# A change to a kernel

A Trainium2 kernel in raw Bass. Each change is traced through the code before it is run; then its result is given, and at the end why.

## The inputs

From the reference program:

~~~python
D_MODEL = 1024
BATCH = 1
SEQ = 512
DEPTH = 4
CHUNK = 64
N_MIXERS = 3
RMS_EPS = 1e-6
ROPE_THETA = 500000.0
NEG_INF = -1e30
D_FF = 4 * D_MODEL
MLA_HEADS = 8
MLA_NOPE = 128
MLA_ROPE = 64
MLA_V = 128
MLA_Q_LORA = 384
MLA_KV_LORA = 256
Q_BLOCK = 128
LRU_WIDTH = D_MODEL
LRU_BLOCKS = 8
LRU_BLOCK = LRU_WIDTH // LRU_BLOCKS
CONV_WIDTH = 4
LRU_C = 8.0
SWA_Q_HEADS = 16
SWA_KV_HEADS = 4
SWA_HEAD_DIM = D_MODEL // SWA_Q_HEADS
SWA_ROT_DIM = SWA_HEAD_DIM // 4
SWA_WINDOW = 128
SWA_WIN_CHUNKS = SWA_WINDOW // CHUNK
N_MLA_LAYERS = (DEPTH + 2) // 3
N_LRU_LAYERS = (DEPTH + 1) // 3
N_SWA_LAYERS = DEPTH // 3
kernel_name = 'hybrid_mla_rglru_swa_chunk_causal'
~~~

The reference program's inputs, by name, type and shape:

~~~text
x: float32 [1, 512, 1024]
positions: int32 [1, 512]
norm_mix: float32 [4, 1024]
norm_mlp: float32 [4, 1024]
norm_final: float32 [1024]
mla_w_in: float32 [2, 1024, 704]
mla_q_norm: float32 [2, 384]
mla_kv_norm: float32 [2, 256]
mla_w_uq: float32 [2, 384, 1536]
mla_w_ukv: float32 [2, 256, 2048]
mla_w_o: float32 [2, 1024, 1024]
lru_w_in: float32 [1, 1024, 2048]
lru_conv_w: float32 [1, 4, 1024]
lru_conv_b: float32 [1, 1024]
lru_w_rgate: float32 [1, 8, 128, 128]
lru_b_rgate: float32 [1, 1024]
lru_w_igate: float32 [1, 8, 128, 128]
lru_b_igate: float32 [1, 1024]
lru_lambda: float32 [1, 1024]
lru_w_out: float32 [1, 1024, 1024]
swa_w_in: float32 [1, 1024, 1536]
swa_b_in: float32 [1, 1536]
swa_sinks: float32 [1, 16]
swa_w_o: float32 [1, 1024, 1024]
swa_b_o: float32 [1, 1024]
mlp_w1: float32 [4, 1024, 4096]
mlp_w2: float32 [4, 4096, 1024]
~~~

## The kernel

This version passes the check below. Parts that the changes do not touch are left out, as marked.

~~~python
from contextlib import ExitStack
import numpy as np
import concourse.bass as bass
from concourse import mybir
ALU = mybir.AluOpType
ACT = mybir.ActivationFunctionType
AX = mybir.AxisListType
F32 = mybir.dt.float32
F32R = mybir.dt.float32r
I32 = mybir.dt.int32
P = 128
D = 1024
T = 512
KC = D // P
# ... lines 15 to 17 left out
NEG = -1e30
CHUNK = 64
# ... lines 20 to 22 left out
NOPE = 128
ROPE = 64
VD = 128
# ... lines 26 to 29 left out
QB = T // P
SW_H = 16
SW_G = 4
SW_D = 64
SLOTS = 4
UNIT = 3 * 2 * (NOPE + ROPE)
PAIR = 2 * T
SLICE = 1024
SLICES = F // SLICE
SLICE_UNITS = 16
ARENA = 12816
# ... lines 41 to 47 stand in the diff
                  ("q_norm", 2 * 3), ("kv_norm", 2 * 2), ("conv_w", 4 * 8), ("conv_b", 8),
                  ("b_rgate", 8), ("b_igate", 8), ("lambda", 8), ("swa_b_qk", 10), ("swa_b_o", 8)):
    COLS[_name] = _at
    _at += _n
# ... lines 52 to 58 stand in the diff
NCONST = C_PICK + 2 * 128
def rope_constants():
    c = np.zeros((P, NCONST), np.float32)
    c[:, C_IDENT:C_IDENT + P] = np.eye(P)
    for n, (rows, rot) in enumerate(((ROPE, ROPE), (SW_D, SW_D // 4))):
        half = rot // 2
        e = (-np.arange(half, dtype=np.float32) / np.float32(half)).astype(np.float64)
        freq = np.power(500000.0, e).astype(np.float32)
        for p in range(P):
            r = p % rows
            if r < rot:
                other = p + half if r < half else p - half
                c[other, C_PERM + n * P + p] = 1.0
                c[p, C_SIGN + n] = -TURN if r < half else TURN
            if p % 32 < half:
                c[p, C_FREQ + n] = freq[p % 32]
# ... lines 75 to 83 stand in the diff
    left = (10 ** 49 << 199) // pi
    parts = []
    for bits in (14, 26, 38, 50):
# ... lines 87 to 91 left out
def weight_units():
    u = []
    def mlp(i):
        for s in range(SLICES):
            for g in range(2):
                u.extend(("w1", i, s, g, kp, PAIR) for kp in range(4))
            for g in range(2):
                u.extend(("w2", i, s, g, kp, PAIR) for kp in range(4))
    def square(name, j, groups, first=0):
        for g in range(groups):
            u.extend((name, j, first + g, kp, PAIR) for kp in range(4))
# ... lines 103 to 105 left out
        for half in range(2):
# ... lines 107 to 134 left out
    def at(self, name, more=0):
        v = self.n.get(name, 0) + more
        assert self.turn is None or v > 0, (name, v)
        return v if self.turn is None else self.turn * PER_TURN[name] + v
    def add(self, name, k=1):
        self.n[name] = self.n.get(name, 0) + k
    def now(self, name):
        return self.n.get(name, 0)
    def begin(self, turn):
        self.turn, self.before = turn, dict(self.n)
# ... lines 145 to 153 left out
def trunk(nc, A):
# ... lines 155 to 157 left out
    with ExitStack() as ctx:
        def sb(name, shape, dt=F32):
            return ctx.enter_context(nc.sbuf_tensor(name, shape, dt))
        def sem(name):
            return ctx.enter_context(nc.semaphore(name))
        psum = ctx.enter_context(nc.psum_tensor("psum", [P, 4 * PAIR], F32))
# ... lines 164 to 172 left out
        rstd, rstd2 = sb("rstd", [P, T]), sb("rstd2", [P, T])
        cos, sin = sb("cos", [P, T]), sb("sin", [P, T])
        const = sb("const_sb", [P, NCONST])
# ... lines 176 to 179 left out
        def cut(*sizes):
            out, at = {}, 0
            for name, n in sizes:
                out[name] = arena[:, at:at + n]
                at += n
            assert at <= ARENA, at
            return out
        mlp_m = cut(("relu", 2 * PAIR), ("scaled", 2 * PAIR))
        mla_m = cut(("qn", 4 * T), ("qr", 2 * T), ("kn", 4 * T), ("kr", T), ("v", 4 * T), ("rq", T), ("rkv", T),
                    ("pt", ATT), ("p", 2 * ATT))
        lru_m = cut(("xc", 8 * T), ("rit01", 6 * T), ("rit23", 6 * T), ("gate0", 4 * T + 16))
        rit = [[lru_m["rit01" if n < 2 else "rit23"][:, (3 * (n % 2) + w) * T:(3 * (n % 2) + w + 1) * T]
                for w in range(3)] for n in range(4)]
# ... lines 193 to 200 stand in the diff
        sp4, spm8 = small[:, 72:80], small[:, 80:88]
        var4, root4, rstd4, step4, token_scale = (small[:, 97 + 4 * n:101 + 4 * n] for n in range(5))
        rstd2_4 = small[:, 64:68]
        diag = var
        late_squares = [arena[:, (KC + n) * T:(KC + n + 1) * T] for n in range(4)]
        ident = const[:, C_IDENT:C_IDENT + P]
        def col(name, k=0, n=1):
            return cols[:, COLS[name] + k:COLS[name] + k + n]
        def chunk(t, k, n=1):
            return t[:, k * T:(k + n) * T]
        def area(a):
            return psum[:, a * PAIR:(a + 1) * PAIR]
        def bank(a, b=0):
            return psum[:, a * PAIR + b * T:a * PAIR + (b + 1) * T]
        def twice(t):
            return t.unsqueeze(1).to_broadcast([P, 2, T])
        def two(t):
            return t.rearrange("p (a n) -> p a n", a=2)
# ... lines 219 to 228 left out
        psum_done = sem("psum_done")
        area_free = [sem(f"area_free{a}") for a in range(5)]
# ... lines 231 to 243 left out
        vec_step = sem("vec_step")
        act_step = sem("act_step")
        turns_ready = sem("turns_ready")
# ... lines 247 to 253 stand in the diff
        gate_done = sem("gate_done")
        lam_exp = sem("lam_exp")
        softplus = sem("softplus")
# ... lines 257 to 269 left out
        HI = [chunk(h_hi, k) for k in range(KC)]
        LO = [chunk(h_lo, k) for k in range(KC)]
        UHI = [chunk(u_hi, k) for k in range(KC)]
        ULO = [chunk(u_lo, k) for k in range(KC)]
# ... lines 274 to 283 left out
        jobs = {}
# ... lines 285 to 289 left out
        def _(sp):
            c = Counts()
            def source(u, turn):
                kind = u[0]
                rows = "(a p) n -> p a n"
# ... lines 295 to 308 left out
            def load(u, turn=None):
# ... lines 310 to 317 left out
                elif u[0] == "mla_in_tail":
# ... lines 319 to 321 left out
                    sp.dma_start(to[:, :, 0:192], src).then_inc(w_loaded[slot], 16)
                    sp.dma_start(to[:, :, 192:256], src[:, :, 128:192]).then_inc(w_loaded[slot], 16)
                elif u[0] == "mla_uq":
                    to = to.rearrange("p (a n) -> p a n", a=3)
                    for hh in range(2):
# ... lines 327 to 331 left out
                        sp.dma_start(to[:, :, at:at + ROPE], src[:, :, NOPE:]).then_inc(w_loaded[slot], 16)
                else:
                    src = source(u, turn)
                    sp.dma_start(to.rearrange("p (a n) -> p a n", n=src.shape[2]), src).then_inc(w_loaded[slot], 16)
                c.add("unit")
            sp.dma_start(cols[:, :], A["cols"]).then_inc(cols_loaded, 16)
            for p in range(4):
# ... lines 339 to 341 left out
                if p == 1:
                    for part in (slice(0, C_FREQ), slice(C_PICK, NCONST)):
                        sp.dma_start(const[:, part], A["const"][:, part]).then_inc(const_loaded, 16)
            for n, (kind, i) in enumerate(PHASES):
                start = starts[n]
                if kind == "swa":
                    sp.dma_start(swa_m["bv"], A["swa_bv"].partition_broadcast(P)).then_inc(extra_loaded, 16)
                    sp.dma_start(swa_m["sinks"], A["swa_sinks"].partition_broadcast(P)).then_inc(extra_loaded, 16)
# ... lines 350 to 370 left out
        def _(pe):
            c = Counts()
            def claim(a):
                need(pe, area_free[a], c.at(f"area{a}"))
                c.add(f"area{a}")
# ... lines 376 to 478 left out
            def mla(j):
# ... lines 480 to 496 left out
                def queries(areas):
# ... lines 498 to 508 left out
                    for k in range(3):
                        mm = product(bank(areas[1]), (wh[:, k, 2 * NOPE:], wl[:, k, 2 * NOPE:]),
# ... lines 511 to 513 left out
                def keys(a):
# ... lines 515 to 517 left out
                    for hh in range(2):
                        for k in range(2):
                            mm = product(bank(a, hh), (wh[:, k, hh, 0:NOPE], wl[:, k, hh, 0:NOPE]),
# ... lines 521 to 523 left out
                def values(a):
                    claim(a)
                    wh, wl = (w.rearrange("p (k h n) -> p k h n", k=2, h=2) for w in unit())
                    for t in range(QB):
                        at = slice(t * P, (t + 1) * P)
                        out = area(a)[:, t * 256:(t + 1) * 256].rearrange("p (h n) -> p h n", h=2)
                        for k in range(2):
                            mm = product(out, (UHI[3 + k][:, at], ULO[3 + k][:, at]),
# ... lines 532 to 542 left out
                def scores(i):
                    rows = slice(ROPE * (i % 2), ROPE * (i % 2) + ROPE)
                    for a, blocks in ((0, (3, 2)), (1, (1, 0))):
                        claim(a)
                        for b in blocks:
                            keys_n = P * (b + 1)
                            at = S_OFF[b] - (0 if a == 0 else 896)
                            out = area(a)[:, at:at + keys_n]
                            q_at = slice(b * P, (b + 1) * P)
                            nc.tensor.matmul(out, chunk(qn, i)[:, q_at], chunk(kn, i)[:, 0:keys_n],
                                             start=True, stop=False)
                            mm = nc.tensor.matmul(out, chunk(qr, i // 2)[rows, q_at], kr[rows, 0:keys_n],
                                                  start=False, stop=True)
                        mm.then_inc(psum_done, 1)
                        c.add("psum_done")
                def transposes(i):
                    c.add("p")
                    pe.wait_ge(p_ready, c.now("p"))
                    p = mla_m["p"][:, (i % 2) * ATT:(i % 2 + 1) * ATT]
                    for a, tiles in ((2, (0, 1)), (3, (2, 3))):
                        claim(a)
                        for j in tiles:
                            for b in range(j, QB):
                                at = T_OFF[j] + P * (b - j) - (0 if a == 2 else 896)
                                mm = nc.tensor.transpose(area(a)[:, at:at + P],
                                                         p[:, S_OFF[b] + P * j:S_OFF[b] + P * (j + 1)], ident)
                        mm.then_inc(psum_done, 1)
                        c.add("psum_done")
                def weighted(i):
                    pe.wait_ge(area_free[2], c.at("area2"))
                    pe.wait_ge(area_free[3], c.at("area3"))
                    claim(4)
                    for jt in range(QB):
                        n = T - P * jt
                        mm = nc.tensor.matmul(bank(3, 1)[:, P * jt:T], v[:, jt * T + i * VD:jt * T + (i + 1) * VD],
                                              mla_m["pt"][:, T_OFF[jt]:T_OFF[jt] + n],
                                              start=jt == 0, stop=jt == QB - 1, skip_group_check=True)
                    mm.then_inc(psum_done, 1)
# ... lines 581 to 589 left out
                pe.wait_ge(area_free[1], c.at("area1"))
                for half in range(2):
# ... lines 592 to 602 left out
                    if half == 1:
                        pe.wait_ge(area_free[4], c.at("area4"))
# ... lines 605 to 608 left out
                    pe.wait_ge(area_free[3], c.at("area3"))
                    attention(half)
                base = c.now("area4") - (H - 1)
                for g in range(2):
                    def heads(kp):
                        pe.wait_ge(area_free[4], base + 2 * kp + 2)
# ... lines 615 to 617 left out
            def lru():
# ... lines 619 to 624 left out
                def gates(half):
                    next_unit_ready()
                    wh, wl = unit()
                    for n in range(4):
# ... lines 629 to 631 left out
                        for b in range(2):
                            at = slice(b * T + n * P, b * T + (n + 1) * P)
                            mm = product(bank(n % 2, b), (wh[:, at], wl[:, at]), (UHI[k], ULO[k]), True, True)
                        if n < 3:
                            mm.then_inc(psum_done, 1)
                            c.add("psum_done")
                    mm.then_inc(unit_done, 1)
                    c.add("tensor_unit")
                jobs["gates", 0], jobs["gates", 1] = c.now("area0"), c.now("area1")
                gates(0)
                square_group((2, 3), HI, LO, anything)
                jobs["gate", 0] = c.now("area2"), c.now("area3")
                gates(1)
                square_group((2, 3), HI, LO, anything)
                jobs["gate", 1] = c.now("area2"), c.now("area3")
                down(0)
                down(1)
            def swa():
                def swaps(a, p):
                    def run():
                        pe.wait_ge(biased, 2 if p == 4 else 2 * p + 4)
                        claim(a)
                        for b in range(2):
                            mm = swap_rows(bank(a, b), 1, chunk(swa_m["q"], 2 * p + b) if p < 4
                                           else chunk(swa_m["p"], b))
                        mm.then_inc(psum_done, 1)
                        c.add("psum_done")
                    return run
# ... lines 660 to 666 stand in the diff
                    h_chunks(kp)
                    next_unit_ready()
                    wh, wl = unit()
                    for kk in range(2):
                        k = 2 * kp + kk
                        for m in range(2):
                            at = slice(kk * T + m * P, kk * T + (m + 1) * P)
                            mm = product(bank(0, m), (wh[:, at], wl[:, at]), (HI[k], LO[k]), k == 0, k == KC - 1)
                        for t in range(QB):
                            tok = slice(t * P, (t + 1) * P)
                            at = slice(kk * T + 256, kk * T + 512)
                            mm = product(area(1)[:, t * 256:(t + 1) * 256], (HI[k][:, tok], LO[k][:, tok]),
                                         (wh[:, at], wl[:, at]), k == 0 and t % 2 == 0, k == KC - 1, skip=True)
                    mm.then_inc(unit_done, 1)
                    c.add("tensor_unit")
                c.add("h", 8)
                spread(2)
                square_group((3, 2), HI, LO, anything, {2: swaps(0, 4)})
# ... lines 685 to 737 stand in the diff
                    if i >= 2:
                        weighted(i - 2)
                    if i >= 1:
                        transposes(i - 1)
# ... lines 742 to 748 stand in the diff
                    square_group((0, 1) if g == 0 else (2, 3), UHI, ULO, heads if g == 0 else anything,
                                 {1: last_but_one, 2: lambda: weighted(KC - 1)} if g == 0 else None)
            pe.wait_ge(ones_set, 1)
            for kind, i in PHASES:
# ... lines 753 to 760 left out
                else:
                    claim(2)
                    before = 8 * (len(PHASES) - 1) + 5 * sum(k == "mla" for k, _ in PHASES)
                    for n, source in enumerate([ssq] + late_squares):
# ... lines 765 to 768 left out
                        for t in range(QB):
                            mm = nc.tensor.matmul(bank(2)[:, t:t + 1], source[:, t * P:(t + 1) * P], ones[:, 0:1],
                                                  start=n == 0 and t == 0, stop=n == len(late_squares),
                                                  skip_group_check=True)
                    mm.then_inc(psum_done, 1)
# ... lines 774 to 777 left out
        def _(dve):
            c = Counts()
            def link(ins):
                ins.then_inc(vec_step, 1)
                c.add("vec_step")
                dve.wait_ge(vec_step, c.now("vec_step"))
            def free(ins, a):
                ins.then_inc(area_free[a], 1)
                c.add(f"area{a}")
            def exact(t):
                return t.bitcast(F32)
            def split(n):
                for _ in range(n):
                    if c.now("unit") == len(units):
                        return
                    at = c.now("unit") % SLOTS * UNIT
                    to = slice(at, at + units[c.now("unit")][-1])
                    dve.wait_ge(w_hi_done, c.at("unit", 1))
                    nc.vector.tensor_tensor(w_lo[:, to], w_raw[:, to], exact(w_hi[:, to]), ALU.subtract
                                            ).then_inc(w_ready, 1)
                    c.add("unit")
            def sum_ready():
                c.add("psum_done")
                dve.wait_ge(psum_done, c.at("psum_done"))
# ... lines 802 to 827 left out
            def norm_columns(out, a, n, inner=False, scale=1.0):
# ... lines 829 to 834 left out
                dve.wait_ge(area_free[a], c.at(f"area{a}"))
# ... lines 836 to 842 left out
                nc.vector.tensor_tensor(diag[:, :].rearrange("p (b n) -> p b n", b=QB),
                                        ident.unsqueeze(1).to_broadcast([P, QB, P]),
                                        out.unsqueeze(2).to_broadcast([P, QB, P]), ALU.mult).then_inc(diag_ready, 1)
                if not inner:
                    link(nc.vector.tensor_tensor(rstd2_4, rstd4, rstd4, ALU.mult))
            def spread_in(to, a=2):
                sum_ready()
                free(nc.vector.tensor_copy(to, bank(a)), a)
                dve.wait_ge(area_free[a], c.at(f"area{a}"))
# ... lines 852 to 1012 left out
                            free(nc.vector.tensor_copy(mla_m["pt"][:, 896:ATT], area(3)[:, 0:384]), 3)
# ... lines 1014 to 1069 left out
            def lru(gain):
# ... lines 1071 to 1075 left out
                for n in range(4):
                    ins = nc.vector.memset(pads[n][:, 0:3], 0.0)
                link(ins)
                def fill_pads(g):
                    for k in range(4 * g, 4 * g + 4):
# ... lines 1081 to 1089 left out
                        ins = nc.vector.tensor_tensor(pads[k % 4][:, 3:], bank(a, k % 2), rstd[:, :], ALU.mult)
# ... lines 1091 to 1093 left out
                def conv(k):
                    pad, out = pads[k % 4], chunk(m["xc"], k)
                    dve.wait_ge(tap_done, k + 1)
                    for w in range(1, 4):
                        ins = nc.vector.scalar_tensor_tensor(out=out, in0=pad[:, w:w + T], scalar=col("conv_w", 8 * w + k),
# ... lines 1099 to 1101 left out
                    ins.then_inc(xc_done, 1)
# ... lines 1103 to 1114 left out
                def decay(k):
                    r, i, t = rit[k % 4]
                    dve.wait_ge(decay_in, k + 1)
                    ins = nc.vector.scalar_tensor_tensor(out=r, in0=r, scalar=1.0, in1=t, op0=ALU.add, op1=ALU.mult)
                    ins.then_inc(decay_used, 1)
# ... lines 1120 to 1196 left out
                y_lo(2)
                y_lo(3)
                split(5)
# ... lines 1200 to 1206 stand in the diff
                split(1)
                def rows_in(g):
                    sum_ready()
                    for q in range(2):
                        if q:
                            units_passed(4)
                        a = 3 - q if g == 0 else q
                        free(nc.vector.tensor_tensor(two(chunk(m["q"], 4 * g + 2 * q, 2)), two(area(a)),
                                                     twice(rstd[:, :]), ALU.mult), a)
                def rotate_queries(p, a):
                    sum_ready()
                    q = chunk(m["q"], 2 * p, 2)
                    rotate(q, area(a), a, scratch, wide=True)
                    nc.vector.tensor_tensor(q, q, scratch, ALU.add).then_inc(mixed, 1)
                c.add("tensor_unit", 4)
                spread_in(rstd[:, :])
                free(nc.vector.tensor_tensor(two(kraw), two(area(0)), twice(rstd[:, :]), ALU.mult), 0)
                dve.wait_ge(extra_loaded, 32)
                for t in range(QB):
                    ins = nc.vector.scalar_tensor_tensor(out=m["v"][:, t * 256:(t + 1) * 256],
                                                         in0=area(1)[:, t * 256:(t + 1) * 256],
# ... lines 1228 to 1233 stand in the diff
                rotate(kraw, area(0), 0, scratch, wide=True)
                for g in range(SW_G):
                    src = slice(64 * (g % 2), 64 * (g % 2) + 64)
                    for half in range(2):
                        ins = nc.vector.tensor_tensor(chunk(m["kd"], g)[64 * half:64 * half + 64, :],
                                                      chunk(kraw, g // 2)[src, :], chunk(scratch, g // 2)[src, :],
                                                      ALU.add)
                ins.then_inc(mixed, 1)
# ... lines 1242 to 1245 left out
                rotate_queries(0, 2)
                split(1)
                dve.wait_ge(mixed, 2)
# ... lines 1249 to 1302 stand in the diff
                        rotate_queries(3, 3)
                        dve.wait_ge(mixed, 5)
# ... lines 1305 to 1318 stand in the diff
            def final():
                dve.wait_ge(x_ready, 4 * SLICES * sum(k == "mlp" for k, _ in PHASES))
                for k in range(KC):
                    ins = nc.vector.tensor_scalar(chunk(arena, k), chunk(x, k), col("norm_final", k), None, ALU.mult)
                link(ins)
                norm_columns(rstd4, 2, D)
                sum_ready()
                c.add("area2")
                for p in range(KC // 2):
                    t = two(chunk(arena, 2 * p, 2))
                    nc.vector.tensor_tensor(t, t, twice(bank(2)), ALU.mult).then_inc(out_ready, 1)
# ... lines 1330 to 1338 left out
                for name in ("psum_done", "tensor_unit", "area0", "area1", "area2", "area3", "area4"):
                    assert c.now(name) == passed[n].get(name, 0), (kind, i, name, c.now(name), passed[n])
        @block.scalar
        def _(act):
# ... lines 1343 to 1345 left out
            act.dma_start(const[:, some], A["const"][:, some]).then_inc(freq_loaded, 16)
            act.wait_ge(cols_loaded, 16)
            def link(ins):
                ins.then_inc(act_step, 1)
                c.add("act_step")
                act.wait_ge(act_step, c.now("act_step"))
            def split(n):
                for _ in range(n):
                    if c.now("unit") == len(units):
                        return
                    u = units[c.now("unit")]
                    slot = c.now("unit") % SLOTS
                    to = slice(slot * UNIT, slot * UNIT + u[-1])
                    c.add(f"loaded{slot}", 16 * LOADS.get(u[0], 1))
                    act.wait_ge(w_loaded[slot], c.at(f"loaded{slot}"))
                    need(act, unit_done, c.at("unit", 1 - SLOTS))
                    nc.scalar.activation(w_hi[:, to], w_raw[:, to], ACT.Copy).then_inc(w_hi_done, 1)
                    c.add("unit")
            def sum_ready():
                c.add("psum_done")
                act.wait_ge(psum_done, c.at("psum_done"))
# ... lines 1367 to 1369 left out
            def prepare(p, gain, ready, first=False):
                ready(p)
                pair = (2 * p, 2 * p + 1)
                if gain:
                    for k in pair:
                        nc.scalar.activation(HI[k], chunk(x, k), ACT.Copy, scale=col(*gain(k))).then_inc(h_hi_done, 1)
# ... lines 1376 to 1389 left out
            def norm_root():
                sum_ready()
                nc.scalar.activation(root[:, :], bank(2), ACT.Sqrt, bias=eps_col, scale=1.0 / D).then_inc(root_done, 1)
# ... lines 1393 to 1399 left out
            def squared_relu(g):
                a = 2 * g
                for q in range(2):
# ... lines 1403 to 1408 left out
                    nc.scalar.activation(chunk(mlp_m["relu"], 2 * q, 2), area(a + q), ACT.Relu
                                         ).then_inc(area_free[a + q], 1)
# ... lines 1411 to 1463 left out
            def mla(n, j, gain):
# ... lines 1465 to 1489 left out
                def attention(half):
                    for i in range(HALF_HEADS + 1):
                        at = 4 * (i % 2)
                        if i < HALF_HEADS:
                            for a, blocks in ((0, (3, 2)), (1, (1, 0))):
# ... lines 1495 to 1498 left out
                                for b in blocks:
                                    n_keys = P * (b + 1)
                                    ins = nc.scalar.activation(
                                        mla_m["p"][:, (i % 2) * ATT + S_OFF[b]:(i % 2) * ATT + S_OFF[b] + n_keys],
                                        area(a)[:, S_OFF[b] - off:S_OFF[b] - off + n_keys], ACT.Exp,
                                        bias=nmax[:, at + b:at + b + 1], accum_out=total[:, at + b:at + b + 1])
# ... lines 1505 to 1523 left out
            nmax = small[:, 0:16]
            total = small[:, 16:32]
            sink_part = small[:, 48:64]
            def lru(n, gain):
# ... lines 1528 to 1534 left out
                def first_tap(k):
# ... lines 1536 to 1538 left out
                    nc.scalar.activation(chunk(m["xc"], k), pads[k % 4][:, 0:T], ACT.Identity,
                                         scale=col("conv_w", k), bias=col("conv_b", k)).then_inc(tap_done, 1)
                def xc_hi(k):
                    act.wait_ge(xc_done, k + 1)
                    nc.scalar.activation(UHI[k], chunk(m["xc"], k), ACT.Copy).then_inc(xc_hi_done, 1)
                def gates(half):
                    for k in range(4 * half, 4 * half + 4):
# ... lines 1546 to 1553 left out
                        nc.scalar.activation(i, bank(k % 2, 1), ACT.Sigmoid, bias=col("b_igate", k)
                                             ).then_inc(area_free[k % 2], 1)
                        c.add(f"gates{k % 2}")
                        if k % 2:
                            act.wait_ge(area_free[0], gate_jobs(0, c.now("gates0")))
                            act.wait_ge(area_free[1], gate_jobs(1, c.now("gates1")))
                            for kk in (k - 1, k):
                                r, i, t = rit[kk % 4]
                                nc.scalar.activation(t, r, ACT.Tanh, scale=sp4[:, kk:kk + 1]).then_inc(tanh_done, 1)
                        if k == 5:
                            split(1)
                def rough_decay(half):
                    for k in range(4 * half, 4 * half + 4):
                        act.wait_ge(tanh_done, k + 1)
                        r = rit[k % 4][0]
                        nc.scalar.activation(r, r, ACT.Exp, scale=spm8[:, k:k + 1]).then_inc(decay_in, 1)
# ... lines 1570 to 1577 left out
                def gelu(g):
                    for q in range(2):
                        act.wait_ge(area_free[2 + q], jobs["gate", g][q])
# ... lines 1581 to 1631 left out
            def swa(n, gain):
                m = swa_m
# ... lines 1634 to 1637 left out
                def bias(p, a, job):
                    act.wait_ge(area_free[a], job)
                    for k in (2 * p, 2 * p + 1):
                        t = chunk(m["q"], k) if p < 4 else chunk(m["p"], k % 2)
                        nc.scalar.activation(t, t, ACT.Identity, bias=col("swa_b_qk", k)).then_inc(biased, 1)
                c.add("psum_done", 6)
                c.add("tensor_unit", 12)
                bias(4, 0, jobs["k"])
                split(3)
                bias(0, 3, jobs["q", 0])
                bias(1, 2, jobs["q", 1])
# ... lines 1649 to 1683 stand in the diff
            def gate_jobs(a, k):
                return jobs["gates", a] + k
            act.wait_ge(ones_set, 1)
# ... lines 1687 to 1698 left out
                for name in ("psum_done", "tensor_unit"):
                    assert c.now(name) == passed[n].get(name, 0), (kind, i, name, c.now(name), passed[n])
        @block.gpsimd
        def _(pool):
            c = Counts()
            g = nc.gpsimd
            def link(ins):
                ins.then_inc(pool_step, 1)
                c.add("step")
                pool.wait_ge(pool_step, c.now("step"))
# ... lines 1709 to 1718 left out
            def angles(kind):
                ang, head, rest, n, total = (tab_m[k] for k in ("ang", "head", "rest", "n", "sum"))
# ... lines 1721 to 1748 left out
                blocks = const[:, C_BLOCK:C_BLOCK + QB].unsqueeze(2).to_broadcast([P, QB, P])
# ... lines 1750 to 1809 left out
~~~

## The check

Each version is built for the chip and then run in the instruction-level simulator with its race detector on. The run must end, and the outputs must be finite and agree with the reference within bounds. A version can fail by a data race, a semaphore race, a deadlock, NaN or inf, wrong values, a read of memory that it has not written, or a refusal by the build. The simulator fills memory that was never written with NaN and refuses most reads of bytes that still belong to an earlier tile.

## Change 1, to the kernel above

~~~diff
--- before.py
+++ after.py
@@ -41,7 +41,7 @@
 S_OFF = {3: 0, 2: 512, 1: 896, 0: 1152}
 T_OFF = {0: 0, 1: 512, 2: 896, 3: 1152}
 ATT = 1280
-W_ATT = 1792
+W_ATT = 2 * T
 COLS = {}
 _at = 0
 for _name, _n in (("norm_mix", DEPTH * 8), ("norm_mlp", DEPTH * 8), ("norm_final", 8),
@@ -52,7 +52,7 @@
 NCOLS = _at
 C_IDENT, C_PERM = 0, 128
 C_MASK = C_PERM + 2 * 128
-C_FREQ = C_MASK + 256
+C_FREQ = C_MASK
 C_SIGN = C_FREQ + 2
 C_BLOCK = C_SIGN + 2
 C_PICK = C_BLOCK + QB
@@ -75,9 +75,6 @@
             c[(r % half if r < rot else 31)::32, C_PICK + n * P + p] = 1.0
     for b in range(QB):
         c[32 * b:32 * b + 32, C_BLOCK + b] = 1.0
-    c[:CHUNK, C_MASK:C_MASK + CHUNK] = NEG
-    c[:CHUNK, C_MASK + 3 * CHUNK:C_MASK + 4 * CHUNK] = NEG
-    c[CHUNK:, C_MASK:C_MASK + 2 * CHUNK] = NEG
     return c
 def turn_parts():
     pi = 31415926535897932384626433832795028841971693993751
@@ -193,8 +190,8 @@
         pads = [lru_m["gate0"][:, n * (T + 3):(n + 1) * (T + 3)] for n in range(4)]
         gate = [lru_m["gate0"][:, 0:PAIR], lru_m["gate0"][:, PAIR:2 * PAIR],
                 lru_m["rit01"][:, 0:PAIR], lru_m["rit01"][:, PAIR:2 * PAIR]]
-        swa_m = cut(("q", 8 * T), ("kd", 4 * T), ("v", 4 * 256), ("bv", 256), ("sinks", 16), ("pt", W_ATT),
-                    ("p", 2 * W_ATT))
+        swa_m = cut(("q", 8 * T), ("kd", 4 * T), ("v", 4 * 256), ("v_back", 4 * 256), ("bv", 256), ("sinks", 16),
+                    ("less_sinks", 16), ("pt", W_ATT), ("p", 2 * W_ATT), ("rot", PAIR))
         tab_m = cut(("before", 17 * T), ("pos", P), ("ang", P), ("head", P), ("rest", P), ("n", P), ("sum", P),
                     ("wide_sin", T), ("wide_cos", T))
         eps_col = small[:, 96:97]
@@ -247,7 +244,6 @@
         rows_ready = sem("rows_ready")
         mixed = sem("mixed")
         nmax_ready = sem("nmax_ready")
-        exp_done = sem("exp_done")
         p_ready = sem("p_ready")
         o_hi_done = sem("o_hi_done")
         y_done = sem("y_done")
@@ -660,7 +656,7 @@
                 hooks = {1: rotary_angles(1), 3: token_sums(2, ssq, 7)}
                 claim(0)
                 claim(1)
-                jobs["k"] = c.now("area0")
+                jobs["k"], jobs["v"] = c.now("area0"), c.now("area1")
                 for kp in range(4):
                     if kp in hooks:
                         hooks[kp]()
@@ -685,53 +681,48 @@
                 jobs["q", 0], jobs["q", 1] = c.now("area3"), c.now("area2")
                 square_group((0, 1), HI, LO, anything, {2: swaps(2, 0), 3: swaps(3, 1)})
                 jobs["q", 2], jobs["q", 3] = c.now("area0"), c.now("area1")
-                def scores(i, half):
-                    claim(half)
-                    for b in (2 * half, 2 * half + 1):
+                def scores(i):
+                    claim(i % 2)
+                    for b in range(QB):
                         for a in range(2):
                             rows = slice(64 * a, 64 * a + 64)
-                            n = 256 if b else 128
-                            mm = nc.tensor.matmul(bank(half, a)[:, b % 2 * 256:b % 2 * 256 + n],
-                                                  chunk(swa_m["q"], i)[rows, b * P:(b + 1) * P],
-                                                  chunk(swa_m["kd"], i // 2)[rows, (b + 1) * P - n:(b + 1) * P],
-                                                  start=True, stop=True, skip_group_check=True)
+                            for e in range(2):
+                                q_from = b * P + e * CHUNK
+                                n = CHUNK if q_from == 0 else 2 * CHUNK
+                                mm = nc.tensor.matmul(bank(i % 2, a)[CHUNK * e:CHUNK * e + CHUNK, (b + 1) * P - n:(b + 1) * P],
+                                                      chunk(swa_m["q"], i)[rows, q_from:q_from + CHUNK],
+                                                      chunk(swa_m["kd"], i // 2)[rows, q_from + CHUNK - n:q_from + CHUNK],
+                                                      start=True, stop=True, skip_group_check=True)
                     mm.then_inc(psum_done, 1)
                     c.add("psum_done")
-                def transposes(i, last_area=1):
+                def transposes(i):
                     c.add("p")
                     pe.wait_ge(p_ready, c.now("p"))
                     p = swa_m["p"][:, (i % 2) * W_ATT:(i % 2 + 1) * W_ATT]
-                    for ar, tiles in ((2, (0, 1)), (3, (2,)), (last_area, (3,))):
-                        claim(ar)
-                        at = 0
-                        for j in tiles:
-                            for a in range(2):
-                                for b in (j, j + 1):
-                                    if b < QB:
-                                        off = a * P if b == 0 else 256 + (b - 1) * 512 + a * 256 + (j - b + 1) * P
-                                        mm = nc.tensor.transpose(area(ar)[:, at:at + P], p[:, off:off + P], ident)
-                                        at += P
-                        mm.then_inc(psum_done, 1)
-                        c.add("psum_done")
+                    claim(2)
+                    claim(3)
+                    for k in range(2 * QB):
+                        mm = nc.tensor.transpose(area(2)[:, k * P:(k + 1) * P], p[:, k * P:(k + 1) * P], ident)
+                    mm.then_inc(psum_done, 1)
+                    c.add("psum_done")
                 def weighted(i):
                     pe.wait_ge(area_free[2], c.at("area2"))
                     pe.wait_ge(area_free[3], c.at("area3"))
                     claim(4)
-                    for a in range(2):
-                        for j in range(QB):
-                            n = 256 if j < 3 else 128
-                            at = j * 512 + a * n
-                            v_at = j * 256 + (i // 2) * 64
-                            mm = nc.tensor.matmul(bank(3, 1)[64 * a:64 * a + 64, j * P:j * P + n],
-                                                  swa_m["v"][:, v_at:v_at + 64], swa_m["pt"][:, at:at + n],
-                                                  start=j == 0, stop=j == 3, skip_group_check=True)
+                    for b in range(QB):
+                        v_at = slice(b * 256 + (i // 2) * 64, b * 256 + (i // 2) * 64 + 64)
+                        for e, values in ((0, swa_m["v_back"]), (1, swa_m["v"])):
+                            tok = b * P + e * CHUNK
+                            for a in range(2):
+                                mm = nc.tensor.matmul(bank(3, 1)[64 * a:64 * a + 64, tok:tok + CHUNK], values[:, v_at],
+                                                      swa_m["pt"][:, a * T + tok:a * T + tok + CHUNK],
+                                                      start=True, stop=True, skip_group_check=True)
                     mm.then_inc(psum_done, 1)
                     c.add("psum_done")
                 for i in range(KC):
                     if i in (0, 4):
                         pe.wait_ge(mixed, 3 if i == 0 else 5)
-                    scores(i, 0)
-                    scores(i, 1)
+                    scores(i)
                     if i == 0:
                         swaps(2, 2)()
                         swaps(3, 3)()
@@ -742,7 +733,7 @@
                 base = c.now("area4") - (KC - 2)
                 def last_but_one():
                     weighted(KC - 2)
-                    transposes(KC - 1, 2)
+                    transposes(KC - 1)
                 for g in range(2):
                     def heads(kp):
                         pe.wait_ge(area_free[4], base + 2 * kp + 2)
@@ -1200,7 +1191,7 @@
                 add_product(gain)
             def swa(gain):
                 m = swa_m
-                scratch = m["p"][:, 2 * PAIR:3 * PAIR]
+                scratch = m["rot"]
                 split(3)
                 tables = tables_made()
                 norm_columns(rstd4, 2, D)
@@ -1228,6 +1219,8 @@
                                                          scalar=rstd4[:, t:t + 1], in1=m["bv"],
                                                          op0=ALU.mult, op1=ALU.add)
                 free(ins, 1)
+                nc.vector.memset(m["v_back"][0:CHUNK, 0:256], 0.0)
+                nc.vector.tensor_scalar(m["less_sinks"], m["sinks"], -1.0, None, ALU.mult)
                 split(2)
                 dve.wait_ge(area_free[3], tables)
                 sum_ready()
@@ -1249,54 +1242,41 @@
                 rotate_queries(1, 3)
                 rows_in(1)
                 dve.wait_ge(mixed, 3)
-                mask = const[:, C_MASK:C_MASK + 256]
+                for a in range(2):
+                    dve.wait_ge(area_free[a], c.at(f"area{a}"))
+                    nc.vector.memset(two(area(a))[0:CHUNK, :, 0:CHUNK], NEG)
+                freed = {}
+                def eights(t, i):
+                    return t[:, 8 * (i % 2):8 * (i % 2) + 8]
+                def by_head(t):
+                    return t.rearrange("p (a b) -> p a b", a=2)
+                def for_blocks(t, i):
+                    return t[:, 2 * i:2 * i + 2].unsqueeze(2).to_broadcast([P, 2, QB])
+                def largest(i):
+                    sum_ready()
+                    a = i % 2
+                    nm, sp = eights(nmax, i), eights(sink_part, i)
+                    link(nc.vector.tensor_reduce(nm, area(a).rearrange("p (k n) -> p k n", n=P), AX.X, ALU.max,
+                                                 negate=True))
+                    link(nc.vector.scalar_tensor_tensor(out=by_head(nm), in0=by_head(nm), scalar=SW_D ** -0.5,
+                                                        in1=for_blocks(m["less_sinks"], i), op0=ALU.mult, op1=ALU.min))
+                    nc.vector.tensor_tensor(by_head(sp), by_head(nm), for_blocks(m["sinks"], i), ALU.add
+                                            ).then_inc(nmax_ready, 1)
+                    c.add(f"area{a}")
+                    freed[i] = c.now(f"area{a}")
+                def normalised(i):
+                    dve.wait_ge(area_free[i % 2], freed[i])
+                    sums, inv = eights(total, i), eights(inverse, i)
+                    link(nc.vector.tensor_tensor(sums, sums, eights(sink_part, i), ALU.add))
+                    link(nc.vector.reciprocal(inv, sums))
+                    q = m["p"][:, (i % 2) * W_ATT:(i % 2 + 1) * W_ATT].rearrange("p (k n) -> p k n", n=P)
+                    nc.vector.tensor_tensor(q, q, inv.unsqueeze(2).to_broadcast([P, 8, P]), ALU.mult
+                                            ).then_inc(p_ready, 1)
                 for i in range(KC + 1):
-                    at = 8 * (i % 2)
-                    p = m["p"][:, (i % 2) * W_ATT:(i % 2 + 1) * W_ATT]
-                    def blocks(b):
-                        n = 256 if b else 128
-                        return n, (0 if b == 0 else 256 + (b - 1) * 512)
-                    def masked(half):
-                        sum_ready()
-                        for b in (2 * half, 2 * half + 1):
-                            n, off = blocks(b)
-                            for a in range(2):
-                                ins = nc.vector.tensor_tensor_reduce(
-                                    out=p[:, off + a * n:off + (a + 1) * n],
-                                    in0=bank(half, a)[:, b % 2 * 256:b % 2 * 256 + n],
-                                    in1=mask[:, 256 - n:256], scale=SW_D ** -0.5,
-                                    scalar=m["sinks"][:, 2 * i + a:2 * i + a + 1], op0=ALU.add, op1=ALU.max,
-                                    accum_out=nmax[:, at + 2 * b + a:at + 2 * b + a + 1])
-                        free(ins, half)
-                    def normalised(i):
-                        c.add("exp")
-                        dve.wait_ge(exp_done, c.now("exp"))
-                        s8 = slice(8 * (i % 2), 8 * (i % 2) + 8)
-                        link(nc.vector.tensor_tensor(total[:, s8], total[:, s8], sink_part[:, s8], ALU.add))
-                        link(nc.vector.reciprocal(inverse[:, s8], total[:, s8]))
-                        for b in range(QB):
-                            n, off = blocks(b)
-                            for a in range(2):
-                                at = (i % 2) * W_ATT + off + a * n
-                                q = m["p"][:, at:at + n]
-                                k = 8 * (i % 2) + 2 * b + a
-                                ins = nc.vector.tensor_scalar(q, q, inverse[:, k:k + 1], None, ALU.mult)
-                        ins.then_inc(p_ready, 1)
-                    if i == 1:
-                        normalised(0)
                     if i < KC:
-                        masked(0)
-                    if 2 <= i <= KC:
+                        largest(i)
+                    if i >= 1:
                         normalised(i - 1)
-                    if i < KC:
-                        masked(1)
-                        dve.wait_ge(area_free[1], c.at("area1"))
-                        nm = nmax[:, at:at + 8]
-                        link(nc.vector.tensor_scalar(nm, nm, -1.0, None, ALU.mult))
-                        nc.vector.tensor_tensor(sink_part[:, at:at + 8].rearrange("p (b a) -> p b a", a=2),
-                                                nm.rearrange("p (b a) -> p b a", a=2),
-                                                m["sinks"][:, 2 * i:2 * i + 2].unsqueeze(1).to_broadcast([P, QB, 2]),
-                                                ALU.add).then_inc(nmax_ready, 1)
                     if i == 0:
                         rotate_queries(2, 2)
                         dve.wait_ge(mixed, 4)
@@ -1305,14 +1285,10 @@
                         split(1)
                     if i >= 2:
                         head_lo(UHI[i - 2], ULO[i - 2])
-                    if 1 <= i <= KC:
+                    if i >= 1:
                         sum_ready()
-                        free(nc.vector.tensor_copy(m["pt"][:, 0:PAIR], area(2)), 2)
-                        c.add("psum_done")
                         c.add("area3")
-                        sum_ready()
-                        a = 1 if i < KC else 2
-                        free(nc.vector.tensor_copy(m["pt"][:, PAIR + T:W_ATT], area(a)[:, 0:W_ATT - PAIR - T]), a)
+                        free(nc.vector.tensor_copy(m["pt"][:, 0:T], bank(2, 0)), 2)
                 head_lo(UHI[KC - 1], ULO[KC - 1])
                 split(4)
                 add_product(gain, "swa_b_o")
@@ -1649,35 +1625,31 @@
                 split(4)
                 bias(2, 0, jobs["q", 2])
                 bias(3, 1, jobs["q", 3])
+                act.wait_ge(area_free[1], jobs["v"])
+                nc.scalar.activation(m["v_back"][CHUNK:P, :], m["v"][0:CHUNK, :], ACT.Copy)
+                nc.scalar.activation(m["v_back"][0:CHUNK, 256:], m["v"][CHUNK:P, 0:3 * 256], ACT.Copy)
                 for i in range(KC + 1):
-                    at = 8 * (i % 2)
                     if i < KC:
-                        c.add("psum_done", 2)
+                        c.add("psum_done")
+                        c.add("nmax")
+                        act.wait_ge(nmax_ready, c.now("nmax"))
+                        sp = sink_part[:, 8 * (i % 2):8 * (i % 2) + 8]
+                        nc.scalar.activation(sp, sp, ACT.Exp)
+                        for k in range(2 * QB):
+                            at = (i % 2) * W_ATT + k * P
+                            n8 = 8 * (i % 2) + k
+                            ins = nc.scalar.activation(m["p"][:, at:at + P], area(i % 2)[:, k * P:(k + 1) * P], ACT.Exp,
+                                                       bias=nmax[:, n8:n8 + 1], scale=SW_D ** -0.5,
+                                                       accum_out=total[:, n8:n8 + 1])
+                        ins.then_inc(area_free[i % 2], 1)
                     if i == 0:
                         c.add("psum_done", 2)
+                        split(1)
                     if i >= 2:
                         head_hi(UHI[i - 2])
-                    if i < KC:
-                        c.add("nmax")
-                        act.wait_ge(nmax_ready, c.now("nmax"))
-                        sp = sink_part[:, at:at + 8]
-                        nc.scalar.activation(sp, sp, ACT.Exp)
-                        p = m["p"][:, (i % 2) * W_ATT:(i % 2 + 1) * W_ATT]
-                        for b in range(QB):
-                            n_keys, off = (256, 256 + (b - 1) * 512) if b else (128, 0)
-                            for a in range(2):
-                                q = p[:, off + a * n_keys:off + (a + 1) * n_keys]
-                                k = at + 2 * b + a
-                                ins = nc.scalar.activation(q, q, ACT.Exp, bias=nmax[:, k:k + 1],
-                                                           accum_out=total[:, k:k + 1])
-                        ins.then_inc(exp_done, 1)
-                    if i == 0:
-                        split(1)
-                    if 1 <= i <= KC:
-                        c.add("psum_done")
+                    if i >= 1:
                         sum_ready()
-                        nc.scalar.activation(m["pt"][:, PAIR:PAIR + T], bank(3), ACT.Copy).then_inc(area_free[3], 1)
-                        c.add("psum_done")
+                        nc.scalar.activation(m["pt"][:, T:2 * T], bank(2, 1), ACT.Copy).then_inc(area_free[3], 1)
                 head_hi(UHI[KC - 1])
                 split(4)
                 after_mixer(n, gain)
~~~

### Trace

1. The hunks, in order.
- Constants: `W_ATT` goes from 1792 to 1024. `C_FREQ = C_MASK` drops the 256 mask columns, and the mask fill goes.
- `swa_m`: adds `v_back`, `less_sinks` and `rot`.
- Semaphore `exp_done` is removed.
- PE: adds `jobs["v"]`. `scores(i)` now fills area i%2 (two banks), `transposes` fills area 2 only, and `weighted` writes bank(3,1) in 64-token pieces.
- DVE: `scratch` becomes `rot`. Adds a `v_back` memset, `less_sinks`, PSUM memsets of areas 0 and 1, `largest` and `normalised`, and a shorter pt copy.
- ACT: adds two `v_back` copies. Exp now reads PSUM and frees the area, and the pt copy reads bank(2,1).

2. Space. q 4096 + kd 2048 + v 1024 + v_back 1024 + bv 256 + sinks 16 + less_sinks 16 + pt 1024 + p 2048 + rot 1024 = 12576 columns. `assert at <= ARENA` has 12816, so this closes.

3. Is the score geometry right without a mask?
- For b=0, e=0: q_from=0 and n=64, so keys 0:64 go to columns 64:128, partitions 0:64.
- For b=2, e=0: q_from=256 and n=128, so keys 192:320 go to columns 256:384.
- For b=3, e=1: q_from=448, so keys 384:512 go to columns 384:512, partitions 64:128.

The deleted mask left rows 0:64 the window columns 64:192 and rows 64:128 the columns 128:256, which is the same keys. The only unwritten corner per bank is partitions 0:64, columns 0:64. `memset(two(area(a))[0:CHUNK, :, 0:CHUNK], NEG)` covers it, and no later score writes it. Values close.

4. Could two row tiles share a bank? Rows 64a write `bank(i % 2, a)`, so each row tile has its own bank. The two e values are column tiles in different partitions. Each output is a single matmul with start=True, so cleared bits on neighbours cost nothing. This closes.

5. Transposes and values. p column k*128 with k=4a+b becomes area(2) column k*128. DVE copies bank(2,0) to pt[0:512] and ACT copies bank(2,1) to pt[512:1024].
- For e=0, transposed partitions 0:64 hold the previous chunk and 64:128 the current one.
- `v_back[CHUNK:P] <- v[0:CHUNK]` and `v_back[0:CHUNK, 256:] <- v[CHUNK:P, 0:768]` match that. Block 0 is zero, from the DVE memset.

ACT first waits `area_free[1], jobs["v"]`, the free attached to the last v write. PE reaches `v_back` through ACT exp, then area_free, then DVE `normalised`, then `p_ready`. This closes.

6. Counts. PE posts psum_done per trip as scores(i), weighted(i-2), transposes(i-1).
- i=0: scores 1, then two swaps. DVE takes largest, then rotates. ACT adds 1 then 2.
- i=3: scores(3), weighted(1), transposes(2). DVE: `largest`, `head_lo`, `sum_ready`. ACT: add 1, `head_hi`, `sum_ready`.
- i=8: weighted(6) and transposes(7) run in the `last_but_one` hook, and weighted(7) in the next.

Area 2 gets one claim and one DVE free. Area 3 gets one claim and one ACT increment, which DVE mirrors with `c.add("area3")`. The removed `exp_done` wait is replaced by `dve.wait_ge(area_free[i % 2], freed[i])`, which ACT's last exp meets. No deadlock shows.

7. Buffer reuse.
- p slot i%2 is rewritten by ACT after it waited for transposes(i-2) in trip i-1.
- nmax, total and sink_part slot i%2 are rewritten after `normalised(i-2)`.
- pt is rewritten only after transposes(i-1), which PE issues after weighted(i-2). The Trainium skill says matmuls complete in program order.

These close.

8. The PSUM memsets. Who orders them against PE? DVE's order is `rotate_queries(1, 3)` (mixed 3), `rows_in(1)`, `dve.wait_ge(mixed, 3)`, then for a=0 a wait on `area_free[0]` and the memset of area 0.
- In `rows_in(1)`, q=0 gives a=0: its `free` raises area_free[0]. q=1 then drains area 1 and frees it.
- PE reaches `pe.wait_ge(mixed, 3 if i == 0 else 5)`, then `scores(0)`, whose `claim(0)` needs the free from q=0.

Both conditions are met before the memset of area 0 is issued. The memset carries no `then_inc`, and PE waits on nothing that follows it.

9. Could something else hold PE back? `swaps(2, 2)()` and `swaps(3, 3)()` come after `scores(0)`. `biased` is awaited only inside `swaps`. The hooks of the preceding square group, `swaps(2, 0)` and `swaps(3, 1)`, are earlier on PE. So nothing printed delays `scores(0)` past the memset.

After the free, DVE still has the 1024-column q=1 drain, while PE starts 32 small matmuls into banks (0,0) and (0,1). The overlap is therefore likely as well as permitted.

10. Do they touch the same memory? By bytes they do not: the memset takes partitions 0:64, columns 0:64 of each bank, while PE writes partitions 0:64 from column 64 and partitions 64:128 from column 0. By bank × quadrant they do: PE's e=0 outputs land in quadrants 0 and 1 of the banks being memset.

The Trainium skill's PSUM page says that a TensorE write and a VectorE write in one bank × quadrant collide even at disjoint columns, that the hardware does not arbitrate, and that the VectorE write is mostly dropped. The rule is to guard by bank × quadrant. This is a PSUM bank conflict that nothing orders.

11. Area 1: `scores(1)` claims it on the free from `rows_in(1)` q=1, again before its memset. The intervening swaps wait for `biased`, which ACT raises, not the memset. It is unordered too, though later in time.

12. A second gap: `largest(0)` reads all of area 0 after `sum_ready()`, a PE semaphore. The memset has no `link`, so no semaphore orders this VectorE read after that VectorE write. The VectorE page says the drain alone does not make a same-engine read-after-write safe, but that one intervening op removed staleness. The memset of area 1 stands between for area 0, and the reads of area 1 come much later. This is weaker than step 10.

13. Operand legality. The VectorE memset writes fp32 to PSUM, each VectorE op has at most one PSUM input, and ACT reads PSUM. `less_sinks` is written many linked ops before its read. The broadcasts give [P,2,4] on every operand. This closes.

14. Weighing. Arithmetic, counts and space hold. The fault met first is the unguarded memset of areas 0 and 1 against `scores(0)`, a bank conflict whose overlap the order of the frees invites. The missing link to `largest(0)` falls in the same class. The disjoint bytes are the main way it could still go unreported. The forecast is a data race on PSUM.

Verdict before the run: it fails with a data race (chance of passing: 27 in 100).

### Result

The version failed with a data race.

~~~text
PsumBankConflict: PSUM bank conflict (core 0): PE WRITE(psum) and the earlier DVE WRITE(psum) both use PSUM bank 0, partitions 0-31, and nothing orders them: the earlier instruction is DVE instruction #729 and engine PE is only synchronized with DVE instructions through #727.
Prior Instruction I-9454 : DVE Memset wait:S[area_free0]>=39 out=[dt.float32@psum_set:[[4096, 64], [512, 2], [1, 64]]] mode=Const constant=4048155338 
Current Instruction I-4810 :  PE Matmult wait:S[area_free0]>=39 out=[dt.float32@psum_set+64:[[4096, 64], [1, 64]]] in=[dt.float32@arena_set+4096:[[12816, 64], [1, 64]], dt.float32@arena_set:[[12816, 64], [1, 64]]] start_tensor_calc=True stop_tensor_calc=True tile_size=(64, 64) tile_position=(0, 0) 
~~~

## Trying a fix

Steps 8 to 10 found this. The message's `area_free0>=39` is both the memset's wait and the `claim(0)` of `scores(0)`. PE is synchronized only through DVE #727, while the area-0 memset is #729. PE must wait for both memsets, which also closes steps 11 and 12.

~~~diff
--- before.py
+++ after.py
@@ -245,4 +245,5 @@
         mixed = sem("mixed")
         nmax_ready = sem("nmax_ready")
+        corners_set = sem("corners_set")
         p_ready = sem("p_ready")
         o_hi_done = sem("o_hi_done")
@@ -723,4 +724,6 @@
                     if i in (0, 4):
                         pe.wait_ge(mixed, 3 if i == 0 else 5)
+                    if i == 0:
+                        pe.wait_ge(corners_set, 2)
                     scores(i)
                     if i == 0:
@@ -1245,5 +1248,5 @@
                 for a in range(2):
                     dve.wait_ge(area_free[a], c.at(f"area{a}"))
-                    nc.vector.memset(two(area(a))[0:CHUNK, :, 0:CHUNK], NEG)
+                    nc.vector.memset(two(area(a))[0:CHUNK, :, 0:CHUNK], NEG).then_inc(corners_set, 1)
                 freed = {}
                 def eights(t, i):
~~~

Both memsets complete before `scores(0)`, and therefore before `scores(1)`. Through `psum_done` they also precede the reads in `largest`. The memsets wait only for frees by `rows_in(1)`, whose sums PE produced earlier, so no cycle forms. No existing count or space total moves, and the new semaphore takes the place of `exp_done`. The remaining risk is a fault later in the rewritten head loop that the first conflict hid, since the run never got that far. Chance of passing: 79 in 100.

The patched version passed the check.

The run confirms that ordering the memsets before the scores removes the conflict; the patched version was not run on a chip. The increments sit on the memsets, so the fault is cured. `pe.wait_ge(corners_set, 2)` orders more than needed: `scores(0)` needs only the first increment, so its permitted overlap with the area 1 memset is given up. Waiting for 1 there and for 2 before `scores(1)` would keep that. The overlap with the area 1 drain cannot be kept by such a wait, because VectorE issues the area 0 memset after that drain.

## Why change 1 failed

The Trainium skill's PSUM page gives the deciding rule: accesses by two engines must be ordered per bank and quadrant, not per address.

Before the change VectorE only read these score areas in the swa phase. The mask was added on the way to SBUF, and `free(ins, half)` hung on the last of those reads, so the claim covered every access.

A run on a chip could go wrong too: the skill says that overlapping accesses raise an error and mostly drop the VectorE write.

The trace in hindsight. The forecast was right. Steps 8 to 10 decided it, with the right pair and quadrant.

Step 9, "32 small matmuls": 4 blocks, 2 values of a and 2 of e give 16. Its PE start during the q=1 drain was a guess; the message lists the memset as earlier than the first score.

Step 8, "PE waits on nothing that follows it", holds only before the scores; `transposes` later waits for `p_ready`.

Step 13, "[P,2,4] on every operand": `normalised` broadcasts to `[P, 8, P]`.

Step 14, "memset of areas 0 and 1 against `scores(0)`": area 1 meets `scores(1)`.

The result settles that disjoint bytes do not hide the conflict. Step 12's gap is absent from the patched version: memset, `corners_set`, score matmuls and `psum_done` order `largest`. Step 6 leaned partly on left-out lines.

To carry over. When a write to PSUM is added after a drain that already frees the area, check that the free hangs on the added write or that the next matmul into the same bank and quadrant waits for it otherwise, and compare the two by bank and quadrant even where the columns are disjoint.
